# A change to a kernel

A Trainium2 kernel in raw Bass. Each change is traced through the code before it is run; then its result is given, and at the end why.

## The inputs

From the reference program:

~~~python
D_MODEL = 1024
BATCH = 1
SEQ = 2048
DEPTH = 1
DEC_BATCH = 8
DEC_SEQ = 1
PAST_LEN = 2048
PAGE_SIZE = 128
HEAD_DIM = 64
N_HEADS = 8
D_ATT = N_HEADS * HEAD_DIM
D_CONV = D_MODEL - D_ATT
D_MIX = D_ATT + D_CONV
DILATED_CFGS = ((128, 1), (512, 4), (2048, 16))
WIN_MAX = max(w for w, _ in DILATED_CFGS)
ATT_BLK = 128
CONV_W = 31
NUM_BUCKETS = 32
MAX_DISTANCE = WIN_MAX
N_GROUPS = 4
EXPERTS_PER_GROUP = 8
N_EXPERTS = N_GROUPS * EXPERTS_PER_GROUP
TOP_K = 2
D_EXPERT = 512
EXPERT_BLK = 128
EPS = 1e-6
NEG_INF = -1e30
D_IN = 3 * D_ATT + 2 * D_CONV
kernel_name = 'hybrid_dilated_attn_conformer_conv_hmoe_step'
_drawn_inputs = setup_inputs
def setup_inputs(seed: int = 0) -> dict:
    key = jax.random.key(seed)
    ks = jax.random.split(key, 26)
    nrm = lambda k, s, sc: jax.random.normal(k, s, jnp.float32) * sc
    D = D_MODEL
    return {
        'x_prompt': nrm(ks[0], (BATCH, SEQ, D), 1.0),
        'x_sample': nrm(ks[1], (DEC_BATCH, DEC_SEQ, D), 1.0),
        'cache_k': nrm(ks[2], (DEPTH, DEC_BATCH, WIN_MAX, N_HEADS, HEAD_DIM), 1.0),
        'cache_v': nrm(ks[3], (DEPTH, DEC_BATCH, WIN_MAX, N_HEADS, HEAD_DIM), 1.0),
        'state_conv': nrm(ks[4], (DEPTH, DEC_BATCH, CONV_W - 1, D_CONV), 0.5),
        'c_prompt': nrm(ks[5], (BATCH, D), 1.0),
        'c_sample': nrm(ks[6], (DEC_BATCH, D), 1.0),
        'rel_bias': nrm(ks[7], (NUM_BUCKETS, N_HEADS), 0.1),
        'w_ada': nrm(ks[8], (DEPTH, D, 6 * D), 0.5 * D ** -0.5),
        'b_ada': nrm(ks[9], (DEPTH, 6 * D), 0.01),
        'g_norm1': 1.0 + nrm(ks[10], (DEPTH, D), 0.01),
        'w_in': nrm(ks[11], (DEPTH, D, D_IN), D ** -0.5),
        'conv_w': nrm(ks[12], (DEPTH, CONV_W, D_CONV), CONV_W ** -0.5),
        'conv_b': nrm(ks[13], (DEPTH, D_CONV), 0.01),
        'ln_g': 1.0 + nrm(ks[14], (DEPTH, D_CONV), 0.01),
        'ln_b': nrm(ks[15], (DEPTH, D_CONV), 0.01),
        'w_out': nrm(ks[16], (DEPTH, D_MIX, D), D_MIX ** -0.5),
        'g_norm2': 1.0 + nrm(ks[17], (DEPTH, D), 0.01),
        'w_router_group': nrm(ks[18], (DEPTH, D, N_GROUPS), D ** -0.5),
        'b_router_group': nrm(ks[19], (DEPTH, N_GROUPS), 0.01),
        'w_router_expert': nrm(ks[20], (DEPTH, D, N_EXPERTS), D ** -0.5),
        'b_router_expert': nrm(ks[21], (DEPTH, N_EXPERTS), 0.01),
        'w_expert_gate': nrm(ks[22], (DEPTH, N_EXPERTS, D, D_EXPERT), D ** -0.5),
        'w_expert_up': nrm(ks[23], (DEPTH, N_EXPERTS, D, D_EXPERT), D ** -0.5),
        'w_expert_down': nrm(ks[24], (DEPTH, N_EXPERTS, D_EXPERT, D), D_EXPERT ** -0.5),
        'g_final': 1.0 + nrm(ks[25], (D,), 0.01),
    }
def setup_inputs(seed=0):
    import zlib
    import numpy as np
    out = dict(_drawn_inputs(seed))
    spreads = {}
    factors = {'rel_bias': 8.0,
     'b_ada': 3.798,
     'g_norm1': 5.799,
     'conv_b': 8.0,
     'ln_g': 8.0,
     'ln_b': 8.0,
     'g_norm2': 7.69,
     'b_router_group': 8.0,
     'b_router_expert': 15.304,
     'g_final': 32.063}
    for name, (base, spread) in spreads.items():
        noise = np.random.default_rng([zlib.crc32(name.encode()), seed]).standard_normal(out[name].shape)
        drawn = base * np.exp(spread * noise) if base else spread * noise
        out[name] = jnp.asarray(drawn.astype(out[name].dtype))
    for name, factor in factors.items():
        out[name] = (out[name] * factor).astype(out[name].dtype)
    return out
~~~

## The kernel

This version passes the check below. Parts that the changes do not touch are left out, as marked.

~~~python
from contextlib import ExitStack
import math
import numpy as np
import concourse.bass as bass
import concourse.mybir as mybir
from concourse.alu_op_type import AluOpType as ALU
F32 = mybir.dt.float32
F32R = mybir.dt.float32r
I32 = mybir.dt.int32
U32 = mybir.dt.uint32
ACT = mybir.ActivationFunctionType
AX = mybir.AxisListType
ds = bass.ds
P = 128
SEQ = 2048
DEC = 8
D = 1024
KD = D // P
# ... lines 19 to 31 left out
NEXP = GROUPS * PER
DEXP = 512
KF = DEXP // P
EPS = 1e-6
NEG = -1e30
TILES = SEQ // P
ALLT = TILES + 1
ROWS = SEQ + DEC
CAP = (ROWS + P - 1) // P * P
# ... lines 41 to 47 stand in the diff
def t5_bucket(dist):
    n = np.maximum(np.asarray(dist), 0)
    half = BUCKETS // 2
# ... lines 51 to 99 left out
    at, cols = {}, []
    n = 0
    for name, a in parts.items():
        at[name] = (n, a.shape[1])
        cols.append(np.asarray(a, np.float32))
        n += a.shape[1]
    return at, np.ascontiguousarray(np.concatenate(cols, axis=1))
def decoder_step(nc, t, const_at, stop_after=99):
    with ExitStack() as whole:
        def persistent(name, shape, dt=F32):
            return whole.enter_context(nc.sbuf_tensor(name, shape, dt))
# ... lines 111 to 114 left out
        scratch = {
# ... lines 116 to 127 left out
            "slot": nc.dram_tensor("slot_tokens", [NEXP * CAP, 1], I32).ap(),
            "y": nc.dram_tensor("expert_rows", [MAXBLK * P, D], F32).ap(),
        }
        state = {
            "decbias": persistent("decbias", [P, 3 * P + 3]),
            "ct": persistent("CT", [P, KD, 32]),
            "mod_sb": persistent("MOD_", [P, 6 * D // 512 - MOD_FIRST, P]),
            "shared": persistent("SHARED", [P, 2 * D + 2 * HEADS]),
        }
# ... lines 137 to 142 stand in the diff
            state["qk_in"] = [[lasting(f"{x}_in{n}") for n in range(2)] for x in "qk"]
            for name, width in (("arena", KC * SPAN + 4 * 512), ("tapw", KC * (TAPS + 1) + 8)):
                state[name] = both.enter_context(nc.sbuf_tensor(name, [P, width], F32))
            setup_and_projection(nc, t, scratch, const, K, const_at, state)
            for name, shape in (("dec_k", [P, DEC, 3, DATT]), ("dec_v", [P, DEC, 3, DATT])):
                state[name] = both.enter_context(nc.sbuf_tensor(name, shape, F32))
            state["dec_in"] = [[lasting(f"dec_q_in{n}") for n in range(2)]] + [lasting(f"dec_{x}_in") for x in "kv"]
            state["dec_sums"] = both.enter_context(nc.sbuf_tensor("SC", [P, 3, DEC * HEADS], F32))
            own = both.enter_context(nc.sbuf_tensor("WAD", [P, ADA_RING, KD // 2, 512], F32))
            half = KD // 2 * 512
            keys = state["dec_k"][:].rearrange("p b n c -> p (b n c)")
            places = [own[:, n].rearrange("p k n -> p (k n)") for n in range(2)] + [state["arena"][:, half:2 * half], own[:, 2].rearrange("p k n -> p (k n)")]
            places += [keys[:, n * half:(n + 1) * half] for n in range(3)] + [state["arena"][:, 0:half]]
            places += [keys[:, n * half:(n + 1) * half] for n in range(3, DEC * 3 * DATT // half)]
# ... lines 157 to 162 stand in the diff
            if stop_after >= 2:
                prompt_attention(nc, t, scratch, const, state)
# ... lines 165 to 180 stand in the diff
            output_projection_and_routing(nc, t, scratch, const, const_at, state)
        if stop_after >= 5:
            for name, shape in (("gate6", [P, 2, D]), ("gf6", [P, D])):
                state[name] = persistent(name, shape)
            state["mods6_in"] = lasting("mods6_in")
            state["upper"] = persistent("HI0", [P, 3 * D // 64 + KD * DEXP + 5 * D // 64], F32R)[:, 3 * D // 64:3 * D // 64 + KD * DEXP]
            state["x6_in"] = [lasting(f"x6_early_in{n}") for n in range(4)]
            state["dest"] = persistent("dest", [P, ALLT, 2], U32)
# ... lines 189 to 194 left out
    def sem(name):
        mine.append(nc.alloc_semaphore(name))
        return mine[-1]
# ... lines 198 to 209 left out
def setup_and_projection(nc, t, dr, const, K, const_at, state):
    FIRST = MOD_FIRST
    CT = state["ct"]
    CHUNKS = DIN // 512
    QUARTER = KD // 4
    COLUMNS = (3 * DATT + DCONV, 3 * DATT, 0, DATT, 2 * DATT)
    ADA = FIRST * 4
    with ExitStack() as ctx:
# ... lines 218 to 221 left out
        sem = stage_semaphores(nc, ctx)
# ... lines 223 to 230 left out
        GEXT = ARENA[:, 0:KC * SPAN].rearrange("p (c t) -> p c t", c=KC)
        ACC = [ARENA[:, KC * SPAN + n * 512:KC * SPAN + n * 512 + 512] for n in range(2)]
# ... lines 233 to 247 left out
        TP, PJ, GT = ps("TP1", [P, KD, P]), ps("PJ", [P, CHUNKS, 512]), ps("GT", [P, KC, P])
        MP = [PJ[:, FIRST, 0:P], GT[:, 0]]
# ... lines 250 to 260 left out
        picked, gain_ready, shift_ready, taps_psum, taps_ready, hi_ready, lo_ready = (sem("row_picked"), sem("gain_ready"), sem("shift_ready"), sem("taps_psum"), sem("taps_ready"),
                                                                         sem("w_hi_ready"), sem("w_lo_ready"))
# ... lines 263 to 284 left out
        with nc.Block() as block:
            @block.sync
            def _(sp):
# ... lines 288 to 292 left out
                for s in range(ADA + 4 * CHUNKS):
# ... lines 294 to 298 left out
                    if s < ADA:
                        src = w_ada[:, s % 4 * QUARTER:s % 4 * QUARTER + QUARTER, s // 4 * 512:s // 4 * 512 + 512]
                    else:
                        n, ks = quarter(s)
                        src = w_in[:, ks, COLUMNS[n]:COLUMNS[n] + 512]
# ... lines 304 to 372 left out
            def _(pool):
# ... lines 374 to 407 left out
            def _(act):
# ... lines 409 to 508 left out
            def _(dve):
# ... lines 510 to 557 left out
                def convolved(tile):
# ... lines 559 to 566 left out
                    for j in range(TAPS):
                        tap, src, out = taps[:, c, j:j + 1], GEXT[:, c, j:j + w], ACC[j % 2][:, 0:w]
# ... lines 569 to 604 left out
            def _(pe):
# ... lines 606 to 723 left out
def prompt_attention(nc, t, dr, const, state):
# ... lines 725 to 736 left out
    class Round:
# ... lines 738 to 741 left out
        def count(self, back, each=1, more=0):
# ... lines 743 to 766 left out
    with ExitStack() as ctx:
# ... lines 768 to 771 left out
        sem = stage_semaphores(nc, ctx)
# ... lines 773 to 814 left out
        def load_bias(engine, b):
            v = dr["band"][b]
            wide = 2 if b < 2 else 1
# ... lines 818 to 824 left out
        with nc.Block() as block:
            @block.sync
            def _(sp):
# ... lines 828 to 880 left out
            def _(pool):
# ... lines 882 to 914 left out
            def _(dve):
# ... lines 916 to 939 left out
                def maxima(g):
                    b, wide = branch(g.at), keys(g.at) * P
# ... lines 942 to 986 left out
            def _(act):
# ... lines 988 to 1021 left out
                def ahead(g):
# ... lines 1023 to 1030 left out
                    for x, at, products in ((0, 33, 0), (1, 35, 0), (2, 36, 0), (3, 40, 8), (4, 41, 8), (5, 42, 8), (6, 43, 8),
                                            (7, 47, 16), (8, 47, 16)):
                        if g == at:
# ... lines 1034 to 1039 left out
                            col, ks = (MOD_FIRST + x // 2) * 512, slice(x % 2 * KD // 2, (x % 2 + 1) * KD // 2)
# ... lines 1041 to 1066 left out
            def _(pe):
# ... lines 1068 to 1122 left out
                def values(g, back, u):
# ... lines 1124 to 1137 left out
                def round_(g):
# ... lines 1139 to 1141 left out
                    if begun:
                        if g.fixed and g.at == BLOCKS - 1:
                            pe.wait_ge(o_taken, g.count(3, 1, 1))
                        else:
                            pe.wait_ge(qt_ready, g.count(-1, 1, 1))
                        turn_o(g, 2)
                    if g.at or not g.fixed:
                        if not (g.fixed and g.at == BLOCKS - 1):
                            pe.wait_ge(kt_ready, g.count(-1, 1, 1))
# ... lines 1151 to 1156 left out
                    if more:
                        if begun:
                            pe.wait_ge(o_taken, g.count(2, 1, 1))
                        else:
                            pe.wait_ge(qt_ready, g.count(-1, 1, 1))
# ... lines 1162 to 1165 left out
                    else:
                        pe.wait_ge(kt_ready, g.count(-1, 1, 1))
# ... lines 1168 to 1183 left out
                pe.wait_ge(o_taken, last.count(2, 1, 1))
# ... lines 1185 to 1190 left out
                pe.wait_ge(o_taken, last.count(1, 1, 1))
# ... lines 1192 to 1196 left out
def first_rows(state, dr):
# ... lines 1198 to 1201 left out
def decode_mixers(nc, t, dr, const, const_at, state):
# ... lines 1203 to 1205 left out
    CV, SC, dv_in = state["dec_v"], state["dec_sums"], state["dec_in"][2]
    with ExitStack() as ctx:
# ... lines 1208 to 1211 left out
        sem = stage_semaphores(nc, ctx)
# ... lines 1213 to 1221 left out
        CVN, BS, MV, VE, RS, TH = sb("CVN", [DEC, DCONV]), sb("BSD", [DEC, 6]), sb("MVD", [DEC, 2]), sb("VED", [DEC, 1]), sb("RSD", [DEC, 1]), sb("THD", [DEC, DCONV])
        MIX = sb("MIXD", [DEC, D])
        OWN = sb("OWN", [P, DATT])
# ... lines 1225 to 1232 stand in the diff
        OD = [ps(f"OD{g}", [P, DATT]) for g in range(2)]
        SMALL = ps("SMALLD", [BH, HEADS])
        N0P, P8P, AT = SMALL[:, 0:1], SMALL[0:DEC], CP
        MP = [ps(f"MPD{p}", [P, P]) for p in range(2)]
# ... lines 1237 to 1240 left out
        p_ready, p_turned, ptd_ready, od_done, om_ready, at_done = sem("p_ready"), sem("p_turned"), sem("ptd_ready"), sem("od_done"), sem("om_ready"), sem("at_done")
        taps_ready, cstep, conv_sum, var_ready, rs_ready, th_ready, mix_ready, mix_out, state_out = (
            sem("taps_mul"), sem("cstep"), sem("conv_sum"), sem("var_ready"), sem("rs_ready"), sem("th_ready"), sem("mix_ready"), sem("mix_out"), sem("state_out"))
        with nc.Block() as block:
            @block.sync
            def _(sp):
                w = t["w_ada"][0].rearrange("(k p) n -> p k n", p=P)
# ... lines 1248 to 1270 stand in the diff
                sp.wait_ge(state_out, 32)
            @block.gpsimd
            def _(pool):
# ... lines 1274 to 1278 left out
            def _(act):
                def take_modulation(chunks):
                    for n in chunks:
                        act.wait_ge(mod_in_psum, n + 1)
                        nc.scalar.copy(MO[:, n], MP[n % 2][:]).then_inc(mod_ready, 1)
# ... lines 1284 to 1286 left out
                for dst, src in ((WL, t["conv_w"][0, TS:TAPS, :]), (CB, t["conv_b"]), (LG, t["ln_g"]), (LB, t["ln_b"])):
                    act.dma_start(dst[:], src.to_broadcast([DEC, DCONV])).then_inc(conv_in, 16)
# ... lines 1289 to 1292 left out
                nc.scalar.activation(PE_[:], SS[:], ACT.Exp, bias=NMD[:], scale=1.0, accum_out=LD[:]).then_inc(exp_ready, 1)
# ... lines 1294 to 1297 left out
                nc.scalar.activation(TH[:], CVN[:], ACT.Tanh, scale=0.5).then_inc(th_ready, 1)
                take_modulation(range(2, NCH))
                act.wait_ge(mod_ready, NCH)
# ... lines 1301 to 1304 left out
            def _(dve):
# ... lines 1306 to 1343 left out
                nc.vector.tensor_scalar(CVN[:], CVN[:], MV[:, 0:1], RS[:], ALU.subtract, ALU.mult).then_inc(cstep, 1)
# ... lines 1345 to 1352 left out
                for g in range(2):
                    dve.wait_ge(od_done, g + 1)
# ... lines 1355 to 1361 left out
            def _(pe):
                def modulation(chunks):
                    for n in chunks:
                        if n > 1:
# ... lines 1366 to 1375 stand in the diff
                        for q in range(4):
                            mm = nc.tensor.matmul(MP[n % 2][q * 32:q * 32 + 32], const("ones", 1)[:, 0:32], BA[:, n, q * P:q * P + P], start=False, stop=True)
# ... lines 1378 to 1397 left out
                for g in range(2):
# ... lines 1399 to 1401 left out
                    mm.then_inc(od_done, 1)
# ... lines 1403 to 1407 left out
                modulation(range(4, NCH))
def output_projection_and_routing(nc, t, dr, const, const_at, state):
    def rounds(engine, body):
# ... lines 1411 to 1414 left out
        for i in range(TILES - 2, ALLT + 3):
# ... lines 1416 to 1425 left out
    with ExitStack() as ctx:
        def sb(name, shape, dt=F32):
            return ctx.enter_context(nc.sbuf_tensor(name, shape, dt))
        def ps(name, shape):
# ... lines 1430 to 1436 stand in the diff
        NB, ST, CC = branch_tiles(state)
        X = sb("X3", [P, D])
        BM, BE, BW, BT, BD, BRC = (sb("BM", [P, HEADS]), sb("BE", [P, 3, HEADS]), sb("BW", [P, 3, HEADS]), sb("BT", [P, 3, HEADS]), sb("BD", [P, HEADS]), sb("BRC", [P, HEADS]))
        BS, MV, VE, RS, YT, TH = sb("BS3", [P, 6]), sb("MV3", [P, 2]), sb("VE3", [P, 1]), sb("RS3", [P, 1]), sb("YT3", [P, KC, P]), sb("TH3", [P, KC, P])
        MIX, MTH, MTL = sb("MIX", [P, D]), sb("MT_H", [P, KD, P], F32R), sb("MT_L", [P, KD, P], F32R)
# ... lines 1442 to 1448 stand in the diff
                                          sb("V8", [P, 8]), sb("I8", [P, 8], U32), sb("I2", [P, 2]))
        DV, EV, DEN, W1, EID, OH, A, RSEL, R2, SLOT = (sb("DV", [P, 1]), sb("EV", [P, 1]), sb("DEN", [P, 1]), sb("W1R", [P, 2]), sb("EID", [P, 2]), sb("OH", [P, 2, NEXP]),
                                                       sb("AR", [P, NEXP]), sb("RSEL", [P, 2, NEXP]), sb("R2", [P, 2]), sb("SLOT", [P, 2], U32))
        CNT, PAUSE, TOK, SLOTP, NMR = sb("CNT", [P, NEXP]), sb("PAUSE3", [P, 1]), sb("TOK", [P, 1], I32), sb("SLOTP", [P, 2], U32), sb("NMR", [P, 1])
# ... lines 1453 to 1463 left out
        CP, TPS, HPS, OP, SMALL = ps("CP3", [P, KC, P]), ps("TPS3", [P, KD, P]), ps("HPS3", [P, KD, P]), ps("OP3", [P, D]), ps("SMALL", [P, NR + 2 * NEXP])
# ... lines 1465 to 1480 left out
        DECT = TILES
        with nc.Block() as block:
            @block.sync
            def _(sp):
# ... lines 1485 to 1491 left out
                        sp.sem_inc(loading, 1)
                    sp.dma_start(CC[:], dr["conv"].rearrange("(c p) s -> p c s", p=P)[:, :, ds(row, P)]).then_inc(cc_in, 16)
# ... lines 1494 to 1500 stand in the diff
                def round_(i):
                    row, behind, ahead = ((i * P, (i - 1) * P, (i + 2) * P) if isinstance(i, int) else
# ... lines 1503 to 1511 left out
                    if there(i):
                        n = rows_of(i)
                        src = t["x_sample"][:, 0] if n == DEC else t["x_prompt"][0, ds(row, P)]
                        sp.dma_start(X[0:n], src).then_inc(x_in, 16)
# ... lines 1516 to 1518 left out
                    if isinstance(i, int) and i == -1:
                        sp.wait_ge(state["mod_out"], 64)
                        for dst, part in ((GATE, 2), (GAIN, 4), (SHIFT, 3)):
                            sp.dma_start(dst[:, 0], dr["mod"][DEC:DEC + 1, part * D:(part + 1) * D].to_broadcast([P, D])).then_inc(mods_in, 16)
                            sp.dma_start(dst[0:DEC, 1], dr["mod"][0:DEC, part * D:(part + 1) * D]).then_inc(mods_in, 16)
# ... lines 1524 to 1539 left out
                        first_expert("w_expert_up", 1)
                    if isinstance(i, int) and i == TILES:
                        w = t["w_expert_down"][0].rearrange("e (k p) d -> e p k d", p=P)[0]
# ... lines 1543 to 1550 stand in the diff
                sp.wait_ge(slot_out, 16 * 2 * ALLT)
                for n, (at, rows) in enumerate(((0, SMALL_ROWS), (SMALL_ROWS, P))):
                    sp.dma_start(state["first_rows"][0:rows, n:n + 1], dr["slot"][at:at + rows, :]).then_inc(state["first_rows_in"][n], 16)
            @block.gpsimd
            def _(pool):
                pool.iota(state["token"][:], [[P, ALLT]], base=0, channel_multiplier=1).then_inc(preset, 1)
# ... lines 1557 to 1561 left out
                def normalise(i):
# ... lines 1563 to 1570 left out
                    pool.tensor_tensor(NMR[:], const("iota")[:, 0:1], NMR[:], ALU.subtract).then_inc(ln_rs, 1)
                def scale(i):
# ... lines 1573 to 1578 left out
                def keep_weight(i):
                    pool.wait_ge(w_done, i + 1)
                    pool.sem_inc(placing, 1)
                    pool.tensor_copy(column("weight", i), W1[:, None, :]).then_inc(weight_kept, 1)
# ... lines 1583 to 1586 left out
                def place(i, rows):
                    wait(pool, slot_out, i * 32)
                    pool.sem_inc(placing, 1)
                    pool.tensor_copy(TOK[:], state["token"][:, ds(i, 1)]).then_inc(tok_ready, 1)
# ... lines 1591 to 1618 left out
                pool.wait_ge(slot_out, 16 * 2 * ALLT)
                pool.wait_ge(norows_out, 16 * (TILES - 5))
            @block.scalar
            def _(act):
# ... lines 1623 to 1625 left out
                def take_att(i):
# ... lines 1627 to 1629 left out
                    nc.scalar.copy(MTH[:, 0:HA], TPS[:, 0:HA]).then_inc(att_hi, 1)
                def take_conv(i):
                    if isinstance(i, int) and i == DECT:
                        nc.scalar.copy(MTH[:, HA:], TPS[:, HA:]).then_inc(conv_hi, 1)
# ... lines 1634 to 1637 left out
                    for c in range(KC):
                        nc.scalar.activation(TH[:, c], TPS[:, HA + c], ACT.Tanh, scale=LNH[:, 0, c:c + 1], bias=LNH[:, 1, c:c + 1])
                        ins = nc.scalar.activation(YT[:, c], TPS[:, HA + c], ACT.Identity, scale=LN[:, 0, c:c + 1], bias=LN[:, 1, c:c + 1])
                    ins.then_inc(th_ready, 1)
                def take_swish(i):
                    act.wait_ge(swished, i + 1)
# ... lines 1644 to 1650 stand in the diff
                def take_h2(i):
                    act.wait_ge(h2_turned, i + 1)
                    nc.scalar.copy(H2T[:], HPS[:]).then_inc(h2t_ready, 1)
                def route_exps(i):
                    act.wait_ge(gmax_ready, i + 1)
                    nc.scalar.activation(GE[:], LOG[:, 0:GROUPS], ACT.Exp, bias=NG[:], scale=1.0, accum_out=ZG[:]).then_inc(group_exp, 1)
# ... lines 1657 to 1663 left out
                def conv_norm(i):
                    act.wait_ge(ln_rs, i * 4 + 4)
                    wait(act, mix_turned, i)
                    nc.scalar.activation(MIX[:, DATT:], CP[:].rearrange("p c t -> p (c t)"), ACT.Identity, scale=RS[:], bias=NMR[:]).then_inc(y_norm, 1)
                def round_(i):
                    if there(i - 1):
                        take_h2(i - 1)
                    if isinstance(i, int) and i == -1:
                        for k in range(HA):
# ... lines 1673 to 1692 left out
            def _(dve):
                def stt(out, in0, scalar, in1, op0, op1):
                    return nc.vector.scalar_tensor_tensor(out=out, in0=in0, scalar=scalar, in1=in1, op0=op0, op1=op1)
                def branches(i):
# ... lines 1697 to 1699 left out
                    nc.vector.tensor_tensor(BE[:], BM[:, None, :].to_broadcast([P, 3, HEADS]), ST[:, :, 0:HEADS], ALU.subtract).then_inc(astep, 1)
# ... lines 1701 to 1723 left out
                def att_rest(i):
                    dve.wait_ge(att_hi, i + 1)
                    nc.vector.tensor_tensor(MTL[:, 0:HA], TPS[:, 0:HA], MTH[:, 0:HA], ALU.subtract).then_inc(att_lo, 1)
                def swish(i):
# ... lines 1728 to 1730 left out
                    stt(YT[:], TH[:], 1.0, YT[:], ALU.add, ALU.mult).then_inc(swished, 1)
                def conv_rest(i):
                    src = TPS[:, HA:] if isinstance(i, int) and i == DECT else YT[:]
                    dve.wait_ge(conv_hi, i + 1)
# ... lines 1735 to 1741 stand in the diff
                    wait(dve, h2_half, i)
                    nc.vector.tensor_tensor(X2[0:rows], OP[0:rows], GATE[0:rows, which], ALU.mult).then_inc(x2_half, 1)
# ... lines 1744 to 1750 left out
                def norm(i, rows, which):
# ... lines 1752 to 1754 left out
                    stt(H2[0:rows], X2[0:rows], RSTD[0:rows], GAIN[0:rows, which], ALU.mult, ALU.mult).then_inc(h2_half, 1)
# ... lines 1756 to 1762 left out
                def route(i):
# ... lines 1764 to 1780 left out
                    nc.vector.tensor_tensor(DV[:], V8[:, 1:2], V8[:, 0:1], ALU.subtract).then_inc(gap_ready, 1)
                    step(nc.vector.max_index(I8[:], V8[:], L8[:]))
                    assert at[0] == RST
                def choose(i):
# ... lines 1785 to 1787 left out
                    stt(EID[:], GF[:].to_broadcast([P, 2]), float(PER), I2[:], ALU.mult, ALU.add).then_inc(cstep, 1)
# ... lines 1789 to 1792 left out
                def weigh(i):
                    dve.wait_ge(gap_exp, i + 1)
                    wait(dve, weight_kept, i)
                    stt(DEN[:], EV[:], 1.0, ZG[:], ALU.add, ALU.mult).then_inc(cstep, 1)
                    dve.wait_ge(cstep, i * 5 + 4)
                    nc.vector.reciprocal(W1[:, 0:1], DEN[:]).then_inc(cstep, 1)
                    dve.wait_ge(cstep, i * 5 + 5)
                    nc.vector.tensor_tensor(W1[:, 1:2], W1[:, 0:1], EV[:], ALU.mult).then_inc(w_done, 1)
                def rank(i, rows):
# ... lines 1802 to 1809 left out
                    stt(SLOT[:], EID[:], float(CAP), R2[:], ALU.mult, ALU.add).then_inc(slot_ready, 1)
                    dve.wait_ge(counted, i + 1)
                def experts_table(dve):
# ... lines 1813 to 1818 left out
                    numbers, count, T = const("iota"), state["count"], SMALL_ROWS
# ... lines 1820 to 1833 left out
                    then(nc.vector.tensor_copy(NUMBER[:], state["token"][:, 0:1]))
# ... lines 1835 to 1902 left out
                nc.vector.tensor_copy(state["count"][:], NP_[:]).then_inc(count_ready, 1)
# ... lines 1904 to 1907 left out
            def _(pe):
# ... lines 1909 to 1930 left out
                def project(i):
# ... lines 1932 to 1940 left out
                    for ks, hi, lo in ((range(HA), att_hi, att_lo), (range(HA, KD), conv_hi, conv_lo)):
                        pe.wait_ge(hi, i + 1)
                        if first:
                            pe.wait_ge(w_hi_ready, ks[-1] + 1)
# ... lines 1945 to 1947 left out
                        if first:
                            pe.wait_ge(w_lo_ready, ks[-1] + 1)
# ... lines 1950 to 1970 left out
                    nc.tensor.matmul(RP[:], const("before", rows), A[0:rows], start=True, stop=False)
# ... lines 1972 to 1989 left out
                pe.wait_ge(counted, ALLT)
                pe.wait_ge(kstep, ALLT * 2)
# ... lines 1992 to 1994 left out
def experts(nc, t, dr, const, state):
    T = SMALL_ROWS
    with ExitStack() as ctx:
        def sb(name, shape, dt=F32):
            return ctx.enter_context(nc.sbuf_tensor(name, shape, dt))
# ... lines 2000 to 2006 stand in the diff
        S, G, GH, GL, Y = sb("SE", [P, DEXP]), sb("GE5", [P, DEXP]), sb("GH", [P, KF, P], F32R), sb("GL", [P, KF, P], F32R), sb("YE", [P, D])
        XGS, XS = sb("XGS", [T, D]), sb("XS", [P, KD, T])
        SS, GS, GTS, YS = sb("SS5", [P, P]), sb("GS5", [P, P]), sb("GTS", [P, KF, T]), sb("YS", [P, D // 4])
        HI = [state["upper"]] + [sb(f"HI{n}", [P, KD * DEXP], F32R) for n in range(1, 3)]
        LO = [sb(f"LO{n}", [P, KD * DEXP], F32R) for n in range(3)]
        HALF = KD * DEXP // 2
        hi_ready, lo_ready = ([sem(f"{x}_ready{n}") for n in range(3)] for x in ("hi", "lo"))
        xh_ready, gh_ready = sem("xh_ready"), sem("gh_ready")
        XP, AP_, BP, GP, YP = ps("XP", [P, KD, P]), ps("AE", [P, DEXP]), ps("BE5", [P, DEXP]), [ps(f"GP{half}", [P, 2, P]) for half in range(2)], ps("YP", [P, D])
# ... lines 2016 to 2027 left out
        SEL, BASE = sb("SEL", [P, ALLT * 2, NEXP]), sb("BASE", [P, ALLT * 2])
        IDXS, XG0 = sb("IDXS", [T, 1], I32), state["shared"][0:T, D:2 * D]
        FIRST = state["first_rows"]
# ... lines 2031 to 2041 left out
            then(nc.vector.tensor_tensor(SEL[:], SEL[:], state["unit"][:, None, :].to_broadcast([P, ALLT * 2, NEXP]), ALU.mult))
# ... lines 2043 to 2058 left out
        come = (w1_in, w3_in, w2_in)
        with nc.Block() as block:
            @block.sync
            def _(sp):
                w1, w3 = (t[n][0].rearrange("e (k p) f -> e p k f", p=P) for n in ("w_expert_gate", "w_expert_up"))
                w2 = t["w_expert_down"][0].rearrange("e (k p) d -> e p k d", p=P)
                weights = ((W1, w1, w1_in), (W3, w3, w3_in), (W2[:], w2, w2_in))
# ... lines 2066 to 2071 left out
                with sp.Fori(1, NEXP) as e:
                    split = sp.snap(e * 2)
                    smalls = entry(sp, 4, e, 1, LAST)
                    for n, (dst, src, come) in enumerate(weights):
                        sp.wait_ge((sa_done, sb_done, sy_done)[n], smalls)
                        for half in range(2):
                            sp.wait_ge(lo_ready[n], sp.snap(split - 1) if half == 0 else split)
                            sp.dma_start(half_of(dst, half), half_of(src[ds(e, 1)].rearrange("a p k f -> (a p) k f"), half)).then_inc(come[half], 16)
# ... lines 2080 to 2084 left out
                for part, (dst, used) in enumerate(((W1, sa_done), (W3, sb_done), (W2[:], sy_done))):
                    sp.wait_ge(used, every)
                    sp.wait_ge(lo_ready[part], 2 * NEXP)
                    dst = dst.rearrange("p k f -> p (k f)").rearrange("p (n d) -> p n d", d=D)
                    sp.dma_start(dst, x2[part]).then_inc(state["x6_in"][part], 16)
                sp.wait_ge(a_done, sp.snap(entry(sp, 2, LAST, 1, MAXBLK) + 1))
                dst = state["upper"].bitcast(F32).rearrange("p (n d) -> p n d", d=D)
                sp.dma_start(dst, dr["x2"][12 * P:TILES * P].rearrange("(n p) d -> p n d", p=P)).then_inc(state["x6_in"][3], 16)
            @block.gpsimd
            def _(pool):
# ... lines 2095 to 2128 left out
            def _(act):
# ... lines 2130 to 2152 left out
                def small(e, n, meanwhile=None):
                    row = 0 if isinstance(e, int) else out_row(entry(act, 1, e, 0, MAXBLK) * P + n * T, T)
                    act.wait_ge(sa_done, n + 1)
                    nc.scalar.activation(SS[:], APS, ACT.Silu).then_inc(ss_ready, 1)
                    act.wait_ge(sg_turned, n + 1)
                    nc.scalar.copy(GTS[:].rearrange("p k t -> p (k t)"), GPS).then_inc(sgt_ready, 1)
                    take_small(n + 1)
                    if meanwhile is not None:
                        meanwhile()
                    act.wait_ge(sy_out, n * 64 + 64)
                    act.wait_ge(sy_done, n + 1)
                    nc.scalar.copy(YS[:], YPS).then_inc(sy_taken, 1)
                    act.wait_ge(sy_taken, n + 2)
                    for q in range(4):
                        cols = slice(q * (D // 4), (q + 1) * (D // 4))
                        act.dma_start(dr["y"][ds(row, T), cols], YS[q * T:(q + 1) * T]).then_inc(sy_out, 16)
# ... lines 2169 to 2208 left out
            def _(dve):
# ... lines 2210 to 2217 left out
                def small(n):
                    dve.wait_ge(ss_ready, n + 1)
                    dve.wait_ge(sb_done, n + 1)
                    nc.vector.tensor_tensor(GS[:], SS[:], BPS, ALU.mult).then_inc(sg_ready, 1)
# ... lines 2222 to 2260 left out
            def _(pe):
# ... lines 2262 to 2281 left out
                def on_groups(out, x, w, ks):
                    width = w.shape[2] // 4
# ... lines 2284 to 2301 left out
                def small(e, n):
                    static = isinstance(e, int)
                    for half in range(2):
                        pe.wait_ge(w1_in[half], e * 16 + 16)
                        pe.wait_ge(w3_in[half], e * 16 + 16)
                    pe.wait_ge(sx_ready, n + 1)
                    if not static:
                        first = entry(pe, 1, e, 1, MAXBLK)
                        pe.wait_ge(s_ready, first + 1)
                        pe.wait_ge(g_ready, first * 2 + 2)
                    on_groups(APS, XS, W1, KD).then_inc(sa_done, 1)
                    on_groups(BPS, XS, W3, KD).then_inc(sb_done, 1)
                    if static:
                        turn_small_g(n)
                        turn_small(n + 1)
                        pe.wait_ge(first_block_in, 16)
                        pe.wait_ge(sx_ready, n + 2)
                        turn_x(range(KD)).then_inc(x_turned, 1)
                    else:
                        pe.wait_ge(xl_ready, first + 1)
                        turn_small(n + 1)
                        pe.wait_ge(gl_ready, first * 2 + 2)
                        turn_small_g(n)
                    for half in range(2):
                        pe.wait_ge(w2_in[half], e * 16 + 16)
                    if not static:
                        pe.wait_ge(y_taken, first * 2 + 2)
                    pe.wait_ge(sy_taken, n + 1)
                    pe.wait_ge(sgt_ready, n + 1)
                    on_groups(YPS, GTS, W2[:], KF).then_inc(sy_done, 1)
                    if not static:
                        pe.wait_ge(sx_ready, n + 2)
                        pe.sem_inc(turning, 1)
# ... lines 2335 to 2375 left out
                small(0, 0)
                with pe.Fori(0, opening) as e:
                    expert(e, 1)
                with pe.Fori(1, pe.snap(number + 1)) as g:
                    head, behind = run(pe, g)
                    small(head, g)
                    with pe.Fori(head, behind) as e:
                        expert(e, pe.snap(g + 1))
def combine_and_normalise(nc, t, dr, const, state):
    with ExitStack() as ctx:
# ... lines 2386 to 2389 left out
        sem = stage_semaphores(nc, ctx)
        DECT = TILES
        ORDER = [0, 1, 2, DECT] + list(range(3, TILES))
# ... lines 2393 to 2399 stand in the diff
        SSQ, MS, RSTD = sb("SSQ6", [P, 2]), sb("MS6", [P, 2]), sb("RSTD6", [P, 2])
        SHARE = sb("SHARE6", [P, SUMS, 2, P])
        SUM = ps("SUM6", [P, SUMS, D])
        y1_in, y2_in = ([sem(f"{n}6_{p}") for p in range(DEEP)] for n in ("y1_in", "y2_in"))
# ... lines 2404 to 2406 left out
        def rows_of(n):
            return DEC if ORDER[n] == DECT else P
# ... lines 2409 to 2415 stand in the diff
                return LAST4[:, tile - EARLY], state["x6_in"][3]
            return X[:], x_in
        with nc.Block() as block:
            @block.sync
            def _(sp):
                def store(n):
                    sp.wait_ge(out_ready, n + 1)
                    dst = t["y_sample"] if ORDER[n] == DECT else t["y_prompt"][ORDER[n] * P:ORDER[n] * P + P]
                    sp.dma_start(dst, OUT[0:rows_of(n), n % OUTS]).then_inc(out_out[n % OUTS], 16)
                sp.dma_start(X[:], dr["x2"][DECT * P:ROWS]).then_inc(x_in, 16)
                for n in range(ALLT):
                    store(n)
                for p in range(OUTS):
                    sp.wait_ge(out_out[p], 16 * len(range(p, ALLT, OUTS)))
            @block.gpsimd
            def _(pool):
                def fetch(n):
                    if n >= DEEP:
                        pool.wait_ge(summed, n + 1 - DEEP)
                    for which, (y, come) in enumerate(((Y1, y1_in), (Y2, y2_in))):
                        rows = state["dest"][0:rows_of(n), ORDER[n], which:which + 1]
                        pool.indirect_dma_start(y[0:rows_of(n), n % DEEP], None, dr["y"], bass.IndirectOffsetOnAxis(ap=rows, axis=0)).then_inc(come[n % DEEP], 16)
                for n in range(DEEP):
                    fetch(n)
                for n in range(ALLT):
# ... lines 2441 to 2448 left out
            def _(pe):
                for n in range(ALLT):
# ... lines 2451 to 2454 left out
                    for which, (y, come) in enumerate(((Y1, y1_in), (Y2, y2_in))):
                        pe.wait_ge(come[n % DEEP], n // DEEP * 16 + 16)
# ... lines 2457 to 2461 left out
            def _(act):
                def shares(n):
# ... lines 2464 to 2466 left out
                    for which in range(2):
                        nc.scalar.activation(SHARE[0:r, n % SUMS, which], const("ident", r), ACT.Copy,
                                             scale=state["weight"][0:r, ORDER[n], which:which + 1]).then_inc(share_ready, 1)
                def squares(n):
# ... lines 2471 to 2476 left out
                    nc.scalar.activation(SQ[0:r], V[0:r, n % OUTS], ACT.Square, scale=D ** -0.5, accum_out=SSQ[0:r, p:p + 1]).then_inc(ssq_ready, 1)
                    act.wait_ge(ssq_ready, n + 1)
                    nc.scalar.activation(MS[0:r, p:p + 1], SSQ[0:r, p:p + 1], ACT.Identity, bias=const("eps", r)).then_inc(rstd_half, 1)
                def scale(n):
# ... lines 2481 to 2492 left out
            def _(dve):
                def add(n):
                    r, which = rows_of(n), int(ORDER[n] == DECT)
                    v = V[0:r, n % OUTS]
                    x, come = x_of(n)
# ... lines 2498 to 2548 left out
~~~

## The check

Each version is built for the chip and then run in the instruction-level simulator with its race detector on. The run must end, and the outputs must be finite and agree with the reference within bounds. A version can fail by a data race, a semaphore race, a deadlock, NaN or inf, wrong values, a read of memory that it has not written, or a refusal by the build. The simulator fills memory that was never written with NaN and refuses most reads of bytes that still belong to an earlier tile. The race detector takes semaphore waits and drains, with what follows from them, as order. Queue order serves between TensorE's matmuls and transposes, except in the row-tile case below; on another engine it does not order a compute instruction's write after an earlier compute instruction's read, whatever the distance. It also counts as data races, when nothing orders them, two engines on one PSUM bank and 32-partition quadrant, reads included; two matmuls from different row tiles of one tiling mode into one bank and quadrant; and two Pool instructions in which different Q7 cores both read or both write the same 16 partitions, the cores being counted from each operand's start partition. A wait on an engine's compute instruction covers its earlier compute instructions. Most reads of SBUF or PSUM bytes last written under another tensor's name are refused, padding included.

## Change 1, to the kernel above

~~~diff
--- before.py
+++ after.py
@@ -41,7 +41,7 @@
 MAXBLK = NEXP + (2 * ROWS) // P + 1
 ADA_RING = 3
 SMALL_ROWS = 32
-TABLE = 40
+TABLE = 36
 VEC = 384
 NUMW = DATT + 2 * HEADS
 MOD_FIRST = 2 * D // 512
@@ -137,6 +137,7 @@
         late = whole.enter_context(ExitStack())
         lasting = stage_semaphores(nc, late)
         state["mod_out"], state["br_in"], state["cc_in"] = lasting("dec_mod_out"), lasting("br_in"), lasting("cc_in")
+        state["wo_in"] = [lasting(f"wo_in{k}") for k in range(4)]
         with ExitStack() as both:
             lasting = stage_semaphores(nc, both)
             state["cache_out"] = [lasting("cache_k_out"), lasting("cache_v_out")]
@@ -157,6 +158,9 @@
             state["ada"] = [place.rearrange("p (k n) -> p k n", n=512) for place in places]
             state["dec_q"] = [places[n].rearrange("p (b c) -> p b c", c=DATT) for n in (3, 7)]
             state["ada_in"] = [lasting(f"dec_ada_in{n}") for n in range(len(state["ada"]))]
+            values = state["dec_v"][:].rearrange("p b n c -> p (b n c)")
+            state["ada_late"] = [values[:, n * half:(n + 1) * half].rearrange("p (k n) -> p k n", n=512) for n in range(2)]
+            state["out_quarters"] = [places[n].rearrange("p (k d) -> p k d", d=D) for n in (7, 2, 4, 5)]
             state["rows"] = [both.enter_context(nc.sbuf_tensor(f"O{n}", [P, DATT], F32)) for n in range(2)]
             state["stats"] = [both.enter_context(nc.sbuf_tensor(f"ML{n}", [P, 2 * HEADS], F32)) for n in range(4)]
             state["last_out"] = [lasting(f"last_o_out{n}") for n in range(2)] + [lasting("last_ml_out")]
@@ -165,16 +169,24 @@
             if stop_after >= 3:
                 decode_mixers(nc, t, scratch, const, const_at, state)
         if stop_after >= 4:
-            state["wide"] = persistent("WIDE", [P, KD * D])
+            near, gap = KD // 2 * D, 256
+            wide = persistent("WIDE", [P, 2 * near + gap])
+            state["wide"] = wide[:, 0:near], wide[:, near + gap:]
+            between = iter(range(near, near + gap))
+            def small(name, width):
+                at = [next(between) for _ in range(width)][0]
+                state[name] = wide[:, at:at + width]
             lasting = stage_semaphores(nc, late)
             state["first_in"] = [[lasting(f"{x}_w_in{half}") for half in range(2)] for x in ("gate", "up")]
-            state["token"] = persistent("token", [P, ALLT], I32)
+            for name, width in (("token", ALLT), ("first_rows", 16)):
+                small(name, width)
+                state[name] = state[name].bitcast(I32)
             for name in ("rank", "expert", "weight"):
-                state[name] = persistent(name, [P, ALLT, 2])
-            state["count"] = persistent("count", [P, NEXP])
+                small(name, 2 * ALLT)
+                state[name] = state[name].rearrange("p (t n) -> p t n", n=2)
+            for name in ("count", "unit"):
+                small(name, NEXP)
             state["blocks"] = persistent("blocks", [P, 8 * TABLE], I32)
-            state["unit"] = persistent("unit", [P, NEXP])
-            state["first_rows"] = persistent("FIRST_IDX", [P, 16], I32)
             state["first_rows_in"] = [lasting(f"first_idx_in{n}") for n in range(2)]
             state["down"] = persistent("W2E", [P, KF, D])
             state["down_in"] = [lasting(f"down_w_in{half}") for half in range(2)]
@@ -1225,8 +1237,9 @@
         own_in = sem("own_in")
         NCH = 6 * D // 512 - MOD_FIRST
         WA, BA, MO = state["ada"], sb("BAD", [1, NCH, 512]), state["mod_sb"]
-        RINGS = len(WA)
         ada_in, b_in = state["ada_in"], sem("dec_ada_b_in")
+        late_in = [sem(f"dec_ada_late_in{n}") for n in range(2)]
+        PLACE_OF = [(WA[x], ada_in[x], 16) for x in range(11)] + [(WA[x], ada_in[x], 32) for x in (0, 1, 3)] + [(state["ada_late"][n], late_in[n], 16) for n in range(2)]
         w_used, mod_in_psum, mod_ready, mod_out = sem("dec_ada_used"), sem("dec_mod_in_psum"), sem("dec_mod_ready"), state["mod_out"]
         CT = state["ct"]
         STP, PTP, CP = ps("STP", [BH, 3, P]), ps("PTP", [P, 3, BH]), ps("CP", [DEC, DCONV])
@@ -1248,23 +1261,36 @@
                 def weights(x):
                     n, half = divmod(x, 2)
                     col = (MOD_FIRST + n) * 512
-                    if x >= RINGS:
-                        sp.wait_ge(w_used, x + 1 - RINGS)
-                    sp.dma_start(WA[x % RINGS], w[:, half * KD // 2:(half + 1) * KD // 2, col:col + 512]).then_inc(ada_in[x % RINGS], 16)
+                    dst, come, _ = PLACE_OF[x]
+                    sp.dma_start(dst, w[:, half * KD // 2:(half + 1) * KD // 2, col:col + 512]).then_inc(come, 16)
+                def out_weights(k):
+                    src = t["w_out"][0].rearrange("(k p) n -> p k n", p=P)[:, 2 * k:2 * k + 2]
+                    sp.dma_start(state["out_quarters"][k], src).then_inc(state["wo_in"][k], 16)
                 sp.dma_start(R, dr["dec"].rearrange("n b c -> b n c")).then_inc(rows_in, 16)
                 sp.dma_start(BA[:].rearrange("p n c -> p (n c)"), t["b_ada"][0:1, MOD_FIRST * 512:]).then_inc(b_in, 16)
                 at, width = const_at["ownhead"]
                 sp.dma_start(OWN[:], t["constants"][:, at:at + width]).then_inc(own_in, 16)
-                for x in range(9, 2 * NCH):
+                for x in (9, 10):
                     weights(x)
+                for x, replaced in ((11, 0), (12, 1), (13, 3)):
+                    sp.wait_ge(w_used, replaced + 1)
+                    weights(x)
+                sp.wait_ge(w_used, 3)
+                out_weights(1)
                 sp.dma_start(t["new_conv_sample"][:, 0:(TS - 1) * DCONV], t["state_conv"][:, DCONV:]).then_inc(state_out, 16)
                 sp.dma_start(t["new_conv_sample"][:, (TS - 1) * DCONV:], dr["dec"][3]).then_inc(state_out, 16)
+                sp.wait_ge(od_done, 2)
+                for x in (14, 15):
+                    weights(x)
                 for n in range(2):
                     sp.wait_ge(state["last_out"][n], 32)
                 sp.wait_ge(state["last_out"][2], 64)
                 sp.wait_ge(step, 7)
                 for dst, src, come in first_rows(state, dr):
                     sp.dma_start(dst, src).then_inc(state[come], 16)
+                for k, x in ((2, 4), (3, 5), (0, 7)):
+                    sp.wait_ge(w_used, x + 1)
+                    out_weights(k)
                 sp.wait_ge(mix_ready, 2)
                 sp.dma_start(dr["mix"], MIX[:]).then_inc(mix_out, 16)
                 sp.wait_ge(mix_out, 16)
@@ -1366,10 +1392,11 @@
                             pe.wait_ge(mod_ready, n - 1)
                         for half in range(2):
                             x = 2 * n + half
-                            pe.wait_ge(ada_in[x % RINGS], x // RINGS * 16 + 16)
+                            weight, come, count = PLACE_OF[x]
+                            pe.wait_ge(come, count)
                             for k in range(KD // 2):
                                 for q in range(4):
-                                    mm = nc.tensor.matmul(MP[n % 2][q * 32:q * 32 + 32], CT[:, half * KD // 2 + k], WA[x % RINGS][:, k, q * P:q * P + P],
+                                    mm = nc.tensor.matmul(MP[n % 2][q * 32:q * 32 + 32], CT[:, half * KD // 2 + k], weight[:, k, q * P:q * P + P],
                                                           start=half == 0 and k == 0, stop=False)
                             mm.then_inc(w_used, 1)
                         pe.wait_ge(b_in, 16)
@@ -1430,7 +1457,7 @@
             return ctx.enter_context(nc.psum_tensor(name, shape, F32))
         sem = stage_semaphores(nc, ctx)
         NR = GROUPS + NEXP
-        WO = state["wide"][:].rearrange("p (k n) -> p k n", n=D)
+        WO = [half.rearrange("p (k d) -> p k d", d=D) for half in state["wide"]]
         WOH, WOL = sb("WO_H", [P, KD, D], F32R), sb("WO_L", [P, KD, D], F32R)
         GATE, GAIN, SHIFT, G2 = sb("GATE2", [P, 2, D]), sb("GAIN2", [P, 2, D]), sb("SHIFT2", [P, 2, D]), sb("G2", [P, D])
         LN, LNH, WR = sb("LN", [P, 2, KC]), sb("LNH", [P, 2, KC]), sb("WR", [P, KD, NR])
@@ -1442,7 +1469,7 @@
         HA = KD // 2
         w_hi_ready, w_lo_ready, att_hi, att_lo, conv_hi, conv_lo, swished, lnh_ready = (sem("wo_hi_ready"), sem("wo_lo_ready"), sem("mix_att_hi"), sem("mix_att_lo"),
                                                                                          sem("mix_conv_hi"), sem("mix_conv_lo"), sem("mix_swished"), sem("lnh_ready"))
-        wo_in = [sem(f"wo_in{k}") for k in range(4)]
+        wo_in = state["wo_in"]
         X2, SQ, SSQ, MS, RSTD, H2, H2T = sb("X2", [P, D]), sb("SQ3", [P, D]), sb("SSQ3", [P, 1]), sb("MS3", [P, 1]), sb("RSTD3", [P, 1]), sb("H2", [P, D]), sb("H2T", [P, KD, P])
         LOG, G8, GM, GI, GF, NG = sb("LOG", [P, NR]), sb("G8", [P, 8]), sb("GM", [P, 8]), sb("GI", [P, 8], U32), sb("GF", [P, 1]), sb("NG", [P, 1])
         GE, ZG, OG, LS, L8, V8, I8, I2 = (sb("GE", [P, GROUPS]), sb("ZG", [P, 1]), sb("OG", [P, GROUPS]), sb("LS", [P, GROUPS, PER]), sb("L8", [P, PER]),
@@ -1494,7 +1521,7 @@
                 def first_expert(name, n):
                     sp.wait_ge(w_lo_ready, KD)
                     w = t[name][0].rearrange("e (k p) f -> e p k f", p=P)[0]
-                    dst = state["wide"][:].rearrange("p (n k f) -> p n k f", n=2, f=DEXP)[:, n]
+                    dst = state["wide"][n].rearrange("p (k f) -> p k f", f=DEXP)
                     for half in range(2):
                         ks = slice(half * KD // 2, half * KD // 2 + KD // 2)
                         sp.dma_start(dst[:, ks], w[:, ks]).then_inc(state["first_in"][n][half], 16)
@@ -1543,8 +1570,6 @@
                         for half in range(2):
                             ks = slice(half * KF // 2, half * KF // 2 + KF // 2)
                             sp.dma_start(state["down"][:, ks], w[:, ks]).then_inc(state["down_in"][half], 16)
-                for k in range(4):
-                    sp.dma_start(WO[:, 2 * k:2 * k + 2], t["w_out"][0].rearrange("(k p) n -> p k n", p=P)[:, 2 * k:2 * k + 2]).then_inc(wo_in[k], 16)
                 rounds(sp, round_)
                 sp.wait_ge(x2_out, 16 * ALLT + 16)
                 sp.wait_ge(h2_out, 16 * ALLT + 16)
@@ -1644,7 +1669,7 @@
                     nc.scalar.copy(MTH[:, HA:], YT[:]).then_inc(conv_hi, 1)
                 def upper(k):
                     act.wait_ge(wo_in[k // 2], 16)
-                    nc.scalar.activation(WOH[:, k], WO[:, k], ACT.Copy, scale=1.0 if k < HA else 0.5).then_inc(w_hi_ready, 1)
+                    nc.scalar.activation(WOH[:, k], WO[k // HA][:, k % HA], ACT.Copy, scale=1.0 if k < HA else 0.5).then_inc(w_hi_ready, 1)
                 def squares(i, rows):
                     act.wait_ge(x2_ready, i + 1)
                     nc.scalar.activation(SQ[0:rows], X2[0:rows], ACT.Square, scale=D ** -0.5, accum_out=SSQ[0:rows]).then_inc(ssq_ready, 1)
@@ -1735,7 +1760,7 @@
                     nc.vector.tensor_tensor(MTL[:, HA:], src, MTH[:, HA:], ALU.subtract).then_inc(conv_lo, 1)
                 def lower(k):
                     dve.wait_ge(w_hi_ready, k + 1)
-                    stt(WOL[:, k], WO[:, k], 1.0 if k < HA else 0.5, WOH[:, k], ALU.mult, ALU.subtract).then_inc(w_lo_ready, 1)
+                    stt(WOL[:, k], WO[k // HA][:, k % HA], 1.0 if k < HA else 0.5, WOH[:, k], ALU.mult, ALU.subtract).then_inc(w_lo_ready, 1)
                 def gated(i, rows, which):
                     dve.wait_ge(proj_done, i + 1)
                     dve.wait_ge(x2_out, i * 16 + 16)
@@ -2000,7 +2025,7 @@
         def ps(name, shape):
             return ctx.enter_context(nc.psum_tensor(name, shape, F32))
         sem = stage_semaphores(nc, ctx)
-        W1, W3 = (state["wide"][:].rearrange("p (n k f) -> p n k f", n=2, f=DEXP)[:, n] for n in range(2))
+        W1, W3 = (half.rearrange("p (k f) -> p k f", f=DEXP) for half in state["wide"])
         IDX, W2 = sb("IDX", [P, 1], I32), state["down"]
         fetching, turning, ended = sem("fetching"), sem("turning"), sem("rows_ended")
         XG, XH, XL = state["shared"][:, 0:D], sb("XH", [P, KD, P], F32R), sb("XL", [P, KD, P], F32R)
@@ -2393,7 +2418,7 @@
         DEEP, OUTS, SUMS = 4, 3, 3
         GATE, GF, mods_in = state["gate6"], state["gf6"], state["mods6_in"]
         EARLY = 12
-        KEPT = state["wide"][:].rearrange("p (n d) -> p n d", d=D)
+        KEPT = [half.rearrange("p (k d) -> p k d", d=D) for half in state["wide"]]
         LAST4 = state["upper"].bitcast(F32).rearrange("p (n d) -> p n d", d=D)
         X, x_in = sb("X6", [DEC, D]), sem("x_in6")
         Y1, Y2, V, OUT, SQ = sb("Y16", [P, DEEP, D]), sb("Y26", [P, DEEP, D]), sb("V6", [P, OUTS, D]), sb("OUT6", [P, OUTS, D]), sb("SQ6", [P, D])
@@ -2409,7 +2434,7 @@
         def x_of(n):
             tile = ORDER[n]
             if tile < 8:
-                return KEPT[:, tile], state["x6_in"][tile // 4]
+                return KEPT[tile // 4][:, tile % 4], state["x6_in"][tile // 4]
             if tile < EARLY:
                 return state["down"][:, tile - 8], state["x6_in"][2]
             if tile < TILES:
~~~

### Trace

1. Hunks, in order.
- `TABLE` 40 → 36: `blocks` shrinks from `[P, 320]` to `[P, 288]` I32.
- `state["wo_in"]`: four semaphores, now held in `late`, so they outlive the decode stage.
- `ada_late`: two views of `dec_v`, 2048 floats each. `out_quarters`: `places` 7, 2, 4, 5 viewed `[P, 2, D]`.
- `WIDE` grows to 2·4096 + 256 floats; `state["wide"]` becomes two halves; `token`, `first_rows`, `rank`, `expert`, `weight`, `count`, `unit` move into the gap.
- `decode_mixers`: `late_in` (2 semaphores) and `PLACE_OF` (16 entries) replace the ring `x % RINGS`.
- SP in decode: new load order, waits on `w_used` and `od_done`, four `out_weights` DMAs into `out_quarters`.
- PE in decode: waits and weights taken from `PLACE_OF[x]`.
- Output stage: `WO` is the list of `WIDE` halves; `wo_in` comes from `state`; `first_expert` targets `wide[n]`; the four `w_out` loads into `WO` are removed; `upper` and `lower` index `WO[k // HA][:, k % HA]`.
- `experts`: `W1, W3` from the halves. `combine`: `KEPT[tile // 4][:, tile % 4]`.

2. Sizes. `half = KD // 2 * 512` = 2048 floats. `places`: 0, 1 = `own[0]`, `own[1]`; 2 = `arena[2048:4096]`; 3 = `own[2]`; 4, 5, 6 = `keys` thirds 0 to 2 of six pieces; 7 = `arena[0:2048]`; 8, 9, 10 = `keys` pieces 3 to 5, since `DEC * 3 * DATT // half` = 12288/2048 = 6. Eleven places, matching `range(11)`. `MOD_FIRST` = 4, `NCH` = 8, so x runs 0 to 15 and `PLACE_OF` has 11 + 3 + 2 = 16 entries. The counts agree.

3. Ring reuse in decode. Old: x = 11..15 went to places 0..4. New: 11→0, 12→1, 13→3, each with count 32 (16 from the first load, 16 from the second), 14 and 15 → `dec_v` with count 16 on fresh semaphores. `w_used` rises by one per x, on the last matmul of that half; the Trainium skill, TensorE page, states that matmuls complete in program order, so `w_used ≥ r + 1` covers all reads of place r. Waits 1, 2, 4 for places 0, 1, 3 fit. `out_weights(1)` writes place 2 after `w_used ≥ 3`; quarters 2, 3, 0 write places 4, 5, 7 after `w_used ≥` 5, 6, 8. Each overwrite follows PE's read of the modulation weights there.

4. Does `od_done ≥ 2` create a cycle? PE increments `od_done` in the `for g in range(2)` loop, ahead of `modulation(range(4, NCH))`, which alone needs x = 14, 15 (n = 7). SP's earlier waits reach `w_used ≥ 4`, that is n = 0, 1; the old code already had SP wait for `w_used ≥ 5` before x = 15, and x ≤ 7 are loaded in the attention stage. The later wait `w_used ≥ 8` needs n = 3, whose weights 6 and 7 are loaded beforehand. No cycle shows. `od_done ≥ 2` also orders the writes into `dec_v` after PE's value matmuls; any other readers of `CV` would lie in left-out lines.

5. Place 7 is also `dec_q[1]`; quarter 0 overwrites it after `step ≥ 7` and `w_used ≥ 8`. Place 7 already received modulation weights x = 7 in the attention stage, so its query readers were finished before that load, and `w_used ≥ 8` follows it. That chain closes the question.

6. The gap. Widths: `token` 17, `first_rows` 16, three times 34, two times 32: 17 + 16 + 102 + 64 = 199 of 256, so `next(between)` does not run out. Offsets 4096, 4113, 4129, 4163, 4197, 4231, 4263; every element is 4 bytes, aligned. Each of these is written in the output stage under the name `WIDE`, for instance `pool.iota(state["token"][:], ...)`, and the halves end at 4096 and begin at 4352, so `first_expert` and the expert loads do not touch the gap. The lines that index `blocks` by `TABLE` are left out.

7. The moved `w_out` load: who writes `WIDE` before its first read? The first reads are `nc.scalar.activation(WOH[:, k], WO[k // HA][:, k % HA], ACT.Copy, ...)` after `act.wait_ge(wo_in[k // 2], 16)`, and `stt(WOL[:, k], WO[k // HA][:, k % HA], ...)`. The only writer of `WO` before them was the removed `sp.dma_start(WO[:, 2 * k:2 * k + 2], ...)`. The replacement writes `state["out_quarters"][k]`, views of `arena` and `dec_k`. These tensors belong to `both`, which closes before `persistent("WIDE", ...)`. The next write under the name `WIDE` to either half is `first_expert`, behind `sp.wait_ge(w_lo_ready, KD)`, that is after all these reads.

8. Could the addresses coincide by design? Quarters 0 and 1 are `arena[0:2048]` and `arena[2048:4096]`, together 4096 floats = first half (k = 0..3). Quarters 2 and 3 are `keys[0:2048]` and `keys[2048:4096]` = second half (k = 4..7). If `WIDE` takes the address `arena` had, the second half starts at 4352 floats = 17408 bytes. In `both`, `dec_k` follows `arena` and `tapw`; `arena` is `KC * SPAN + 4 * 512` wide, `tapw` is `KC * 32 + 8` = 136 floats for four channel blocks. For `dec_k` at 4352 with `tapw` padded, `arena` would be about 4200 floats, `SPAN` about 542 (512 + 30): 4·542 + 2048 = 4216, plus 136 = 4352. With that `SPAN` the sum is exact, so the layout aims at an overlay; `SPAN` itself is defined in left-out lines. The order is also sound: `wo_in[k // 2] ≥ 16` is the full completion count of that quarter's DMA, one DMA per semaphore.

9. The overlay gives right bytes at best, but under the wrong name. The bytes of `WO[0][:, 0]` were last written by `out_weights(0)` as part of `arena`, and those of `WO[1]` as part of `dec_k`. The check refuses most reads of bytes last written under another tensor's name. `upper(0)` runs in `round_` at `i == -1` and reads `WIDE[0:1024]`, which no instruction has written as `WIDE`. If the addresses do not coincide, the read meets other stale bytes of `both`, and is refused on the same ground.

10. Remaining places. The removed block carried no waits. `x_of`: tile 5 gives `KEPT[1][:, 1]` with `x6_in[1]`, the load into `W3`; tile 3 gives `KEPT[0][:, 3]` with `x6_in[0]`. Both match. Space: `WIDE` grows 1024 bytes, the seven removed tensors and the shorter `blocks` free about 900, so the net change is small. Semaphores rise by four lasting and two local in decode. `dec_v` rewritten under its own name is read by PE under that name.

11. Weighing. The decode-stage waits close on `w_used` and `od_done`; unseen readers of `dec_k` and `dec_v` leave a small chance of an earlier race. The read in `upper(0)` is certain on every schedule: `WIDE` is a new tensor whose halves are read before any write under its name. The run is expected to stop there, with a refused read of bytes still belonging to `arena`.

Verdict before the run: it reads memory that it has not written, or goes out of bounds (chance of passing: 7 in 100).

### Result

The version read memory that it had not written, or went out of bounds.

~~~text
RuntimeError: Attempt to read data for sbuf tensor WIDE (id: 73) accessed memory that's potentially conflicting with
  - arena (line 146, 
~~~

## Trying a fix

Step 9 found it. The message's `WIDE` (id: 73) is the tensor read through `WO`, and `arena` (line 146) is the name under which quarters 0 and 1 were written; the text is cut there. The repair reads all four quarters through `out_quarters`, including those in `dec_k`.

~~~diff
--- before.py
+++ after.py
@@ -1458,5 +1458,5 @@
         sem = stage_semaphores(nc, ctx)
         NR = GROUPS + NEXP
-        WO = [half.rearrange("p (k d) -> p k d", d=D) for half in state["wide"]]
+        WO = state["out_quarters"]
         WOH, WOL = sb("WO_H", [P, KD, D], F32R), sb("WO_L", [P, KD, D], F32R)
         GATE, GAIN, SHIFT, G2 = sb("GATE2", [P, 2, D]), sb("GAIN2", [P, 2, D]), sb("SHIFT2", [P, 2, D]), sb("G2", [P, D])
@@ -1670,5 +1670,5 @@
                 def upper(k):
                     act.wait_ge(wo_in[k // 2], 16)
-                    nc.scalar.activation(WOH[:, k], WO[k // HA][:, k % HA], ACT.Copy, scale=1.0 if k < HA else 0.5).then_inc(w_hi_ready, 1)
+                    nc.scalar.activation(WOH[:, k], WO[k // 2][:, k % 2], ACT.Copy, scale=1.0 if k < HA else 0.5).then_inc(w_hi_ready, 1)
                 def squares(i, rows):
                     act.wait_ge(x2_ready, i + 1)
@@ -1761,5 +1761,5 @@
                 def lower(k):
                     dve.wait_ge(w_hi_ready, k + 1)
-                    stt(WOL[:, k], WO[k // HA][:, k % HA], 1.0 if k < HA else 0.5, WOH[:, k], ALU.mult, ALU.subtract).then_inc(w_lo_ready, 1)
+                    stt(WOL[:, k], WO[k // 2][:, k % 2], 1.0 if k < HA else 0.5, WOH[:, k], ALU.mult, ALU.subtract).then_inc(w_lo_ready, 1)
                 def gated(i, rows, which):
                     dve.wait_ge(proj_done, i + 1)
~~~

Both readers now use the names that `out_weights` wrote, behind the same `wo_in` counts, and `first_expert` still waits for all eight `w_lo_ready` steps. No space or semaphore is added. The risks are the use of views after `both` has closed, a layout that likely puts the quarters exactly under the two halves of `WIDE`, and a race among unseen readers of `dec_v`. A pass is more likely than not. Chance of passing: 77 in 100.

The patched version passed the check.

The run confirms that the reads through `out_quarters` are accepted and that the views outlive `both`. It does not show the offsets, and the patched version was not run on a chip. If the overlay is exact, as the forecast guessed from left-out lines, the same bytes are read in the same order and only the check is quieted. No wait or overlap is given up, and no other printed place needs mending. `TABLE` = 36 was not tested alone.

## Why change 1 failed

The rule comes from the check: most reads of bytes last written under another tensor's name are refused, even when a semaphore orders them. Before the change, `sp.dma_start(WO[:, 2 * k:2 * k + 2], ...)` wrote `w_out` under `WIDE` itself, and the waits on `wo_in` ordered the reads after it.

Likely only the checker objects: 4·542 + 2048 + 136 = 4352 = 4096 + 256, the offset of `dec_k` from `arena`. That needs `SPAN` = 542, `KC` = 4, `TAPS` = 31 and a `WIDE` that starts where `arena` did. The printed kernel lines do not define these three names; no chip run is shown. The patched reads still need `WIDE` to keep new tiles off the released bytes.

The trace in hindsight. Steps 7 and 9 decided it, and both hold.

Step 8 inferred `SPAN` = 542 and `KC` = 4 from left-out definitions. The message confirms that `WIDE` overlaps `arena`, not that the offsets match exactly. Step 2 calls the first three of the six pieces of `keys` thirds; each is a sixth of it. Step 5 says that its chain closes the question, but the waits before the load of x = 7 in the attention stage are left out. Step 9 placed `upper(0)` at `i == -1` from a loop whose body is left out. Step 4's position of the early `modulation` calls and step 6's writers of `rank`, `expert` and `unit` also rest on left-out lines. The patched version keeps the decode waits and `TABLE` = 36, so in the simulator the doubts about other readers of `dec_k` and `dec_v` and about `blocks` are closed.

To carry over. When a load is moved into an earlier stage and lands in a tensor that a later allocation overlays, check that the later reads use the tensor name under which those bytes were last written; the simulator refuses most reads through the new name even when a semaphore wait orders them.
